# A change to a kernel

A Trainium2 kernel in Tile for eight cores. Each change is traced through the code before it is run; then its result is given, and at the end why.

## The inputs

From the reference program:

~~~python
D_MODEL = 1024
BATCH = 1
SEQ = 1024
DEPTH = 1
PLE_DIM = 256
GRID_W = 64
H_DIFF = 4
DH_DIFF = 64
DV_DIFF = 2 * DH_DIFF
H_NA = 8
DH_NA = 64
WIN_R = 8
WIN_C = 16
N_BUCKETS = 32
MAX_DIST = 128
Q_BLOCK = 128
W_A = H_DIFF * DV_DIFF
W_B = H_NA * DH_NA
D_MIX = W_A + W_B
SPLITS = (
    2 * H_DIFF * DH_DIFF,
    2 * H_DIFF * DH_DIFF,
    W_A,
    W_A,
    W_B,
    W_B,
    W_B,
    W_B,
)
D_IN = sum(SPLITS)
EPS = 1e-6
NEG = -1e30
kernel_name = "hybrid_diffattn_natten_encoder_layer"
_first_inputs = setup_float32
_narrow_inputs = setup_float32
~~~

The reference program's inputs, by name, type and shape, before any split over the cores:

~~~text
x: bfloat16 [1, 1024, 1024]
p: bfloat16 [1, 1, 1024, 256]
norm_g: bfloat16 [1, 1024]
w_in: bfloat16 [1, 1024, 4096]
w_out: bfloat16 [1, 1024, 1024]
q_norm_a: bfloat16 [1, 64]
k_norm_a: bfloat16 [1, 64]
lam_q1: bfloat16 [1, 64]
lam_k1: bfloat16 [1, 64]
lam_q2: bfloat16 [1, 64]
lam_k2: bfloat16 [1, 64]
subln_g: bfloat16 [1, 128]
t5_bias: bfloat16 [32, 4]
q_norm_b: bfloat16 [1, 64]
k_norm_b: bfloat16 [1, 64]
na_rpb: bfloat16 [1, 8, 15, 31]
w_ple_gate: bfloat16 [1, 1024, 1024]
w_ple_proj: bfloat16 [1, 256, 1024]
~~~

## The kernel

This version passes the check below.

~~~python
import ml_dtypes
import numpy as np
import concourse.bass as bass
import concourse.tile as tile
from concourse import mybir
from concourse.libnrt import PhysicalAddress, get_dma_mask_from_physical, logical_to_physical_core_id
from contextlib import ExitStack
F32 = mybir.dt.float32
BF16 = mybir.dt.bfloat16
F16 = mybir.dt.float16
ACT = mybir.ActivationFunctionType
ALU = mybir.AluOpType
GROUPS = [list(range(8))]
EPS = 1e-6
NEG = -1e30
BUCKET_STARTS = [
    (-1023, 15), (-90, 14), (-63, 13), (-45, 12), (-31, 11), (-22, 10), (-15, 9), (-11, 8),
    (-7, 7), (-6, 6), (-5, 5), (-4, 4), (-3, 3), (-2, 2), (-1, 1), (0, 0), (1, 17), (2, 18),
    (3, 19), (4, 20), (5, 21), (6, 22), (7, 23), (8, 24), (12, 25), (16, 26), (23, 27),
    (32, 28), (46, 29), (64, 30), (91, 31),
]
def input_shard_spec():
    return {
        "x": (None, ("core_a", "core_b", "hbm"), None),
        "p": (None, None, ("core_a", "core_b", "hbm"), None),
        "t5_bias": (None, ("core_a", "core_b")),
        "na_rpb": (None, ("core_a", "core_b", "hbm"), None, None),
    }
def _onehot():
    m = np.zeros((32, 2048), np.float32)
    rel = np.arange(2048) - 1024
    rel[0] = -1023
    bucket = np.zeros(2048, np.int64)
    for start, b in BUCKET_STARTS:
        bucket[rel >= start] = b
    m[bucket, np.arange(2048)] = 1.0
    return m
def _na_masks():
    col = np.zeros((128, 2, 40), np.float32)
    row = np.zeros((128, 12), np.float32)
    for ri in range(4):
        for ci in range(32):
            q = ri * 32 + ci
            for half, base in ((0, max(ci - 8, 0)), (1, min(ci, 24))):
                for cj in range(40):
                    if not base <= cj < base + 16:
                        col[q, half, cj] = NEG
            for j in range(12):
                if not 0 <= j - ri < 8:
                    row[q, j] = NEG
    return np.concatenate([col.reshape(128, 80), row], axis=1)
def kernel(tc, ins, outs):
    nc = tc.nc
    out = outs[0]
    x = ins["x"][0]
    w_in = ins["w_in"][0]
    w_out = ins["w_out"][0]
    w_gate = ins["w_ple_gate"][0]
    w_proj = ins["w_ple_proj"][0]
    p_in = ins["p"][0, 0]
    onehot_d = nc.inline_tensor(_onehot().astype(ml_dtypes.bfloat16), name="onehot")
    blk = np.kron(np.eye(2), np.ones((64, 64))).astype(np.float32)
    cst_d = nc.inline_tensor(np.concatenate([np.eye(128), blk, _na_masks()], axis=1).astype(ml_dtypes.bfloat16), name="cst_d")
    pid = nc.partition_id()
    head = pid // 2
    half = pid % 2
    LW = 1984
    l_dram = nc.dram_tensor("l_line", (128, LW), BF16)
    rpb_dram = nc.dram_tensor("rpb_line", (32, 560), BF16)
    with ExitStack() as es:
        cst = es.enter_context(tc.sbuf_pool(name="cst", bufs=1))
        wk = es.enter_context(tc.sbuf_pool(name="wk", bufs=2))
        ps = es.enter_context(tc.psum_pool(name="ps", bufs=2))
        nc.scalar.preload_act_table_set("natural_log_exp_and_others")
        def bank(shape, dt=F32, name="b"):
            return ps.tile(shape, dt, tag="b", bufs=4, name=name)
        def pair(shape, dt=F32, name="a"):
            return ps.tile(shape, dt, tag="a", bufs=2, name=name)
        wv = w_in.rearrange("(c p) n -> p c n", p=128)
        xr = cst.tile([128, 1024], BF16, name="xr")
        nc.sync.dma_start(out=xr[:], in_=x[:, :])
        grow = cst.tile([128, 1024], BF16, name="grow")
        nc.scalar.dma_start(out=grow[:], in_=ins["norm_g"][0:1, :].to_broadcast([128, 1024]))
        consts = cst.tile([128, 348], BF16, name="consts")
        nc.scalar.dma_start(out=consts[:], in_=cst_d[:, :])
        zrow = cst.tile([32, 64], BF16, name="zrow")
        nc.gpsimd.memset(zrow[:], 0.0)
        nc.gpsimd.dma_start(out=rpb_dram[:, 0:32], in_=zrow[:, 0:32])
        nc.gpsimd.dma_start(out=rpb_dram[:, 497:560], in_=zrow[:, 0:63])
        nc.gpsimd.dma_start(out=rpb_dram[:, 32:497], in_=ins["na_rpb"][0].rearrange("h a b -> h (a b)").to_broadcast([32, 465]))
        po = cst.tile([128, 256], BF16, name="po")
        nc.sync.dma_start(out=po[:], in_=p_in[:, :])
        wos = cst.tile([128, 1024], BF16, name="wos")
        wB = cst.tile([128, 8, 256], BF16, name="wB")
        wA = cst.tile([128, 8, 512], BF16, name="wA")
        for dst, src in ((0, 2048), (64, 2560), (128, 3072), (192, 3584)):
            nc.sync.dma_start(out=wB[:, :, dst:dst + 64], in_=wv[:, :, bass.ds(pid * 64 + src, 64)])
        KA, VA, QA, ZA = 0, 128, 256, 384
        onehot_b = cst.tile([32, 2048], BF16, tag="onehot", name="onehot_b")
        nc.gpsimd.dma_start(out=onehot_b[:], in_=onehot_d[:, :])
        t5_t = cst.tile([32, 1], BF16, name="t5_t")
        nc.gpsimd.dma_start(out=t5_t[:], in_=ins["t5_bias"][:, :])
        gvec = cst.tile([128, 4], BF16, name="gvec")
        for t, nm, lo in ((2, "q_norm_b", 0), (2, "k_norm_b", 64), (1, "k_norm_a", 0), (1, "k_norm_a", 64),
                          (0, "q_norm_a", 0), (0, "q_norm_a", 64)):
            nc.gpsimd.dma_start(out=gvec[lo:lo + 64, t:t + 1], in_=ins[nm][0].rearrange("(p o) -> p o", o=1))
        t4 = cst.tile([128, 12, 48], BF16, name="t4")
        for ri in range(4):
            off = 32 + (3 - ri) * 31 + 15 - 8
            rb = rpb_dram[0:1, off:off + 1]
            nc.sync.dma_start(out=t4[32 * ri:32 * ri + 32], in_=bass.AP(rb.tensor, rb.offset, [[559, 32], [31, 12], [1, 48]]))
        ident = consts[:, 0:128]
        blk_b = consts[:, 128:256]
        masks = consts[:, 256:348]
        eps_t = cst.tile([128, 1], F32, name="eps_t")
        nc.vector.memset(eps_t[:], EPS)
        epss_t = cst.tile([128, 1], F32, name="epss_t")
        nc.vector.memset(epss_t[:], EPS * 2.0 ** -80)
        sh_t = cst.tile([128, 1], F32, name="sh_t")
        nc.vector.memset(sh_t[:], float(-40 * np.log(2.0)))
        one_t = cst.tile([128, 1], F32, name="one_t")
        nc.vector.memset(one_t[:], 1.0)
        zero_t = cst.tile([128, 1], F32, name="zero_t")
        nc.vector.memset(zero_t[:], 0.0)
        ones_b = cst.tile([128, 640], BF16, name="ones_b")
        nc.vector.memset(ones_b[:], 1.0)
        qb = cst.tile([128, 1024], F16, name="qb")
        kb = cst.tile([128, 1024], F16, name="kb")
        ka = cst.tile([128, 2, 512], F16, name="ka")
        va = cst.tile([128, 8, 128], BF16, name="va")
        q1 = cst.tile([128, 512], F16, name="q1")
        q2 = cst.tile([128, 512], F16, name="q2")
        nc.vector.memset(qb[64:128, :], 0.0)
        nc.vector.memset(kb[64:128, :], 0.0)
        nc.vector.memset(q1[64:128, :], 0.0)
        nc.vector.memset(q2[0:64, :], 0.0)
        prn = [[cst.tile([128, 360 if t in (0, 3) else 480], BF16, name="prn%d%d" % (t, c)) for c in range(2)] for t in range(4)]
        for c in range(2):
            nc.gpsimd.memset(prn[0][c][:, 320:360], 0.0)
            nc.gpsimd.memset(prn[1][c][:, 440:480], 0.0)
            nc.gpsimd.memset(prn[2][c][:, 440:480], 0.0)
            nc.gpsimd.memset(prn[3][c][:, 0:40], 0.0)
        es.enter_context(tc.manual_schedule(engines={mybir.EngineType.PE, mybir.EngineType.Activation, mybir.EngineType.DVE, mybir.EngineType.Pool, mybir.EngineType.SP}))
        identh = cst.tile([128, 128], F16, name="identh")
        nc.vector.tensor_copy(identh[:], ident)
        xTab = cst.tile([128, 2, 8, 4, 128], F16, tag="xT", name="xTab")
        xTa, xTb = xTab[:, 0], xTab[:, 1]
        rstd = cst.tile([128, 1], F32, name="rstd")
        sqx = wk.tile([128, 1024], BF16, tag="prd0", name="sqx")
        nc.scalar.activation(sqx[:], xr[:], ACT.Square, bias=zero_t[:], accum_out=rstd[:])
        xg = wk.tile([128, 1024], F32, tag="nsd", name="xg")
        nc.vector.tensor_tensor(xg[:], xr[:], grow[:], ALU.mult)
        nc.scalar.activation(rstd[:], rstd[:], ACT.Ln, bias=eps_t[:], scale=1.0 / 1024)
        nc.scalar.activation(rstd[:], rstd[:], ACT.Exp, bias=zero_t[:], scale=-0.5)
        xs = [cst.tile([128, 512], F16, name="xs%d" % h) for h in range(2)]
        xn = [cst.tile([128, 4, 128], F16, name="xn%d" % h) for h in range(2)]
        nc.vector.tensor_scalar(xs[0][:], xg[:, 0:512], rstd[:, 0:1], None, ALU.mult)
        nc.scalar.activation(xs[1][:], xg[:, 512:1024], ACT.Copy, scale=rstd[:, 0:1])
        for h in range(2):
            pt = bank([128, 4, 128], F16, name="pt")
            for c in range(4):
                nc.tensor.transpose(pt[:, c, :], xs[h][:, 128 * c:128 * (c + 1)], identh[:])
            if h:
                nc.scalar.copy(xn[h][:], pt[:])
            else:
                nc.vector.tensor_copy(xn[h][:], pt[:])
        with tc.collective(replica_groups=GROUPS, shared_outs=[xTa, xTb], sems=2) as cc:
            ia = cc.remote_dma_broadcast_einops(xTa.rearrange("p r c t -> p r (c t)"), xn[0][:].rearrange("p c t -> p (c t)"), remote_sem=cc.sems[0], repeat="R p f -> S p R f")
            ib = cc.remote_dma_broadcast_einops(xTb.rearrange("p r c t -> p r (c t)"), xn[1][:].rearrange("p c t -> p (c t)"), remote_sem=cc.sems[1], repeat="R p f -> S p R f")
            cc.wait_inc(cc.sems[0], ia, acquire=[xTa])
            cc.wait_inc(cc.sems[1], ib, acquire=[xTb])
        for dst, src in ((KA, 512), (QA, 0), (VA, 1024), (ZA, 1536)):
            nc.gpsimd.dma_start(out=wA[:, :, dst:dst + 128], in_=wv[:, :, bass.ds(head * 128 + src, 128)])
        gsub = cst.tile([128, 1], BF16, name="gsub")
        nc.gpsimd.dma_start(out=gsub[:], in_=ins["subln_g"][0].rearrange("(p o) -> p o", o=1))
        lam_in = cst.tile([128, 4, 64], BF16, name="lam_in")
        for j, nm in enumerate(("lam_q1", "lam_k1", "lam_q2", "lam_k2")):
            nc.gpsimd.dma_start(out=lam_in[:, j, :], in_=ins[nm][0:1, :].to_broadcast([128, 64]))
        kv_block = tc.collective(replica_groups=GROUPS, shared_outs=[ka[:, 1, :], va[64:128]], sems=1, alternate_barrier_sems=True)
        kv = kv_block.__enter__()
        t5_b = cst.tile([32, 128], BF16, name="t5_b")
        nc.vector.tensor_copy(t5_b[:], t5_t[:].to_broadcast([32, 128]))
        lrow = cst.tile([128, 2048], BF16, tag="lrow", name="lrow")
        for j in range(4):
            lps = bank([128, 512], name="lps")
            nc.tensor.matmul(lps[:], lhsT=t5_b[:], rhs=onehot_b[:, 512 * j:512 * (j + 1)], start=True, stop=True)
            if j % 2:
                nc.scalar.copy(lrow[:, 512 * j:512 * (j + 1)], lps[:])
            else:
                nc.vector.tensor_copy(lrow[:, 512 * j:512 * (j + 1)], lps[:])
        woT = cst.tile([128, 8, 128], BF16, name="woT")
        xrT = cst.tile([128, 8, 128], BF16, name="xrT")
        pT = cst.tile([128, 2, 128], BF16, name="pT")
        def transposed(dst, src, n):
            tp = bank([128, n, 128], BF16, name="tp")
            for c in range(n):
                nc.tensor.transpose(tp[:, c, :], src[:, 128 * c:128 * (c + 1)], ident)
            nc.vector.tensor_copy(dst[:], tp[:])
        transposed(xrT, xr, 8)
        transposed(pT, po, 2)
        warm = bank([128, 512], name="warm")
        for _ in range(3):
            nc.tensor.matmul(warm[:], lhsT=ones_b[:, 0:128], rhs=ones_b[:, 128:640], start=True, stop=True)
        nc.sync.dma_start(out=l_dram[:, :], in_=lrow[:, bass.ds(64 - 64 * half, LW)])
        strip_n = cst.tile([128, 1792], BF16, tag="onehot", name="strip_n")
        strip = cst.tile([128, 1792], BF16, name="strip")
        for lo, off in ((0, 192), (64, 64 * LW + 64)):
            base = l_dram[0:1, 0:1]
            nc.sync.dma_start(out=strip_n[lo:lo + 64], in_=bass.AP(base.tensor, base.offset + off, [[LW - 1, 64], [1, 1792]]))
        nc.sync.dma_start(out=wos[:], in_=w_out[bass.ds(pid * 128, 128), :])
        wg = cst.tile([128, 8, 1024], BF16, tag="wg", name="wg")
        nc.sync.dma_start(out=wg[:], in_=w_gate.rearrange("(c p) n -> p c n", p=128))
        wp = cst.tile([128, 2, 1024], BF16, name="wp")
        wo = cst.tile([128, 8, 1024], BF16, name="wo")
        bias_na = cst.tile([128, 2, 2, 12, 40], BF16, name="bias_na")
        for c in range(2):
            o = 8 if c == 0 else 0
            nc.vector.tensor_tensor(bias_na[:, c, 0], t4[:, :, o:o + 40],
                                    masks[:, 40 * c:40 * c + 40].unsqueeze(1).to_broadcast([128, 12, 40]), ALU.add)
            nc.vector.tensor_tensor(bias_na[:, c, 1], bias_na[:, c, 0],
                                    masks[:, 80:92].unsqueeze(2).to_broadcast([128, 12, 40]), ALU.add)
        gs = cst.tile([128, 4], F32, name="gs")
        nc.vector.tensor_scalar(gs[:, 0:1], gvec[:, 0:1], 0.125, None, ALU.mult)
        nc.vector.tensor_copy(gs[:, 1:2], gvec[:, 1:2])
        nc.vector.tensor_scalar(gs[0:64, 2:3], gvec[0:64, 2:3], 0.125, None, ALU.mult)
        nc.vector.tensor_copy(gs[64:128, 2:3], gvec[64:128, 2:3])
        gqa8, gkaf, gqb8 = gs[:, 0:1], gs[:, 1:2], gs[:, 2:3]
        gsub8 = cst.tile([128, 1], F32, name="gsub8")
        def xTc(c):
            return (xTa if c < 4 else xTb), c % 4
        def xhalf(c, sh):
            t, cc_ = xTc(c)
            return t[:, 4 * sh:4 * sh + 4, cc_, :]
        def xown(c):
            t, cc_ = xTc(c)
            return t[:, :, cc_, bass.ds(half * 64, 64)]
        def acc(pp, w, col, rhs_of, cs):
            for c in cs:
                nc.tensor.matmul(pp, lhsT=w[:, c, col:col + 128], rhs=rhs_of(c), start=(c == 0), stop=(c == 7))
        vz = cst.tile([128, 1024], BF16, name="vz")
        zbs = cst.tile([64, 1024], BF16, name="zbs")
        zas = cst.tile([128, 512], F32, name="zas")
        vbn = cst.tile([128, 8, 2, 64], BF16, name="vbn")
        vst = cst.tile([64, 8, 2, 120], BF16, name="vst")
        vg = vz[0:64].rearrange("d (r c) -> d r c", c=64)
        CH = (0, 3, 6, 9, 4, 7, 10, 13)
        pq = [bank([128, 512], name="pq") for _ in range(2)]
        pv_ = [bank([128, 512], name="pv_") for _ in range(2)]
        HI, LO = range(0, 4), range(4, 8)
        for sh in range(2):
            acc(pq[sh][:], wB, 0, lambda c: xhalf(c, sh), HI)
        for sh in range(2):
            acc(pv_[sh][:], wB, 128, lambda c: xhalf(c, sh), HI)
        spb = [pair([128, 512], name="spb") for _ in range(2)]
        sqs = [wk.tile([128, 512], BF16, tag="sqn", name="sqn") for _ in range(2)]
        for sh in range(2):
            acc(pq[sh][:], wB, 0, lambda c: xhalf(c, sh), LO)
            nc.scalar.activation(sqs[sh][:], pq[sh][:], ACT.Square, bias=zero_t[:])
        for sh in range(2):
            acc(pv_[sh][:], wB, 128, lambda c: xhalf(c, sh), LO)
            nc.tensor.matmul(spb[sh][:], lhsT=blk_b, rhs=sqs[sh][:], start=True, stop=True)
            nc.vector.tensor_copy(vz[:, 512 * sh:512 * (sh + 1)], pv_[sh][:])
        def rsqrt(src, scale=1.0 / 64):
            rs = wk.tile([128, 512], F32, tag="rsn", name="rsn")
            nc.scalar.activation(rs[:], src, ACT.Ln, bias=eps_t[:], scale=scale)
            nc.scalar.activation(rs[:], rs[:], ACT.Exp, bias=zero_t[:], scale=-0.5)
            return rs
        def scaled(dst, pp, gv, rs, lo, hi, f=lambda a: a):
            nc.vector.scalar_tensor_tensor(dst, f(pp[lo:hi]), gv[lo:hi], f(rs[lo:hi]), ALU.mult, ALU.mult)
        for sh in range(2):
            rs = rsqrt(spb[sh][:])
            for c in range(2):
                dst = qb[0:64].rearrange("d (t c r w) -> d t c r w", t=4, c=2, r=4)[:, 2 * sh:2 * sh + 2, c]
                scaled(dst, pq[sh], gqb8, rs, 0, 64, lambda a: a.rearrange("d (t r c w) -> d t r c w", t=2, c=2, r=4)[:, :, :, c])
            scaled(kb[0:64, 512 * sh:512 * (sh + 1)], pq[sh], gqb8, rs, 64, 128)
        for k, r in enumerate(CH):
            for c in range(2):
                nc.gpsimd.tensor_copy(vst[:, k, c].rearrange("d (r c) -> d r c", c=40), vg[:, r:r + 3, 24 * c:24 * c + 40])
        yb = cst.tile([64, 1024], BF16, name="yb")
        kg = kb[:].rearrange("d (r c) -> d r c", c=64)
        ROWS = ((0, 8, 4, 0, (0, 1, 2), 0), (0, 11, 0, 1, (0, 1, 2, 3), 0),
                (4, 15, 0, 1, (4, 5, 6, 7), 0), (8, 16, 0, 0, (5, 6, 7), 40))
        N = [{} for _ in range(4)]
        def na_scores(t):
            lo, hi, jr, kind, chunks, lead = ROWS[t]
            nk = (hi - lo) * 40
            sp = pair([128, 2, 512], name="sna")
            N[t]["sp"] = sp
            for c in range(2):
                nc.tensor.matmul(sp[:, c, 0:nk].rearrange("q (r c) -> q r c", c=40),
                                 lhsT=qb[:, 256 * t + 128 * c:256 * t + 128 * c + 128],
                                 rhs=kg[:, lo:hi, 24 * c:24 * c + 40], start=True, stop=True)
        def na_soft(t):
            lo, hi, jr, kind, chunks, lead = ROWS[t]
            nr = hi - lo
            nk = nr * 40
            l = wk.tile([128, 2], F32, tag="lna", name="lna")
            for c in range(2):
                ns = wk.tile([128, 440], F32, tag="nsna", name="nsna")
                mx = wk.tile([128, 1], F32, tag="mxna", name="mxna")
                nc.vector.tensor_tensor_reduce(out=ns[:, 0:nk], in0=N[t]["sp"][:, c, 0:nk],
                                               in1=bias_na[:, c, kind, jr:jr + nr, :].rearrange("q r c -> q (r c)"),
                                               scale=-1.0, scalar=3e38, op0=ALU.add, op1=ALU.min, accum_out=mx[:])
                nc.scalar.activation(prn[t][c][:, lead:lead + nk], ns[:, 0:nk], ACT.Exp, bias=mx[:], scale=-1.0, accum_out=l[:, c:c + 1])
            N[t]["l"] = l
        def na_diag(t):
            rl = wk.tile([128, 2], F32, tag="rlna", name="rlna")
            nc.vector.reciprocal(rl[:], N[t]["l"][:])
            dg = wk.tile([128, 2, 128], BF16, tag="dgna", name="dgna")
            for c in range(2):
                nc.gpsimd.tensor_scalar(dg[:, c, :], ident, rl[:, c:c + 1], None, ALU.mult)
            N[t]["dg"] = dg
        def na_flip(t):
            nch = len(ROWS[t][4])
            pts = wk.tile([128, 2, 4, 128], BF16, tag="ptsna", name="ptsna")
            for c in range(2):
                ptp = bank([128, 4, 128], name="ptna")
                for j in range(nch):
                    nc.tensor.matmul(ptp[0:120, j, :], lhsT=prn[t][c][:, 120 * j:120 * j + 120], rhs=N[t]["dg"][:, c, :], start=True, stop=True)
                if c:
                    nc.scalar.copy(pts[0:120, c, 0:nch, :], ptp[0:120, 0:nch, :])
                else:
                    nc.vector.tensor_copy(pts[0:120, c, 0:nch, :], ptp[0:120, 0:nch, :])
            N[t]["pts"] = pts
        def na_av(t):
            chunks = ROWS[t][4]
            if t % 2 == 0:
                N[0]["op"] = bank([64, 2, 2, 128], name="ona")
            op = N[0]["op"]
            for c in range(2):
                for j, k in enumerate(chunks):
                    nc.tensor.matmul(op[:, c, t % 2, :], lhsT=vbn[0:120, k, c, :], rhs=N[t]["pts"][0:120, c, j, :], start=(j == 0), stop=(j == len(chunks) - 1))
        def na_out(t):
            for c in range(2):
                yv = yb[:].rearrange("d (r c) -> d r c", c=64)[:, 4 * t:4 * t + 8, 32 * c:32 * c + 32]
                zv = zbs[:].rearrange("d (r c) -> d r c", c=64)[:, 4 * t:4 * t + 8, 32 * c:32 * c + 32]
                nc.vector.tensor_tensor(yv, N[0]["op"][:, c].rearrange("d t (r c) -> d (t r) c", c=32), zv, ALU.mult)
        def b_values(g):
            pvt = bank([128, 4, 2, 64], BF16, name="pvt")
            for j in range(4):
                for c in range(2):
                    nc.tensor.transpose(pvt[0:120, j, c, :], vst[:, 4 * g + j, c], ident[0:64, 0:64])
            nc.vector.tensor_copy(vbn[0:120, 4 * g:4 * g + 4], pvt[0:120])
        def silu(dst, src, lo, hi, n, dt):
            zc = wk.tile([128, n], dt, tag="zc", name="zc")
            (nc.gpsimd if dt == BF16 else nc.vector).tensor_scalar(zc[lo:hi], src, -60.0, None, ALU.max)
            e = wk.tile([128, n], F32, tag="nsd", name="se")
            nc.scalar.activation(e[lo:hi], zc[lo:hi], ACT.Exp, bias=zero_t[lo:hi], scale=-1.0)
            nc.scalar.activation(e[lo:hi], e[lo:hi], ACT.Ln, bias=one_t[lo:hi])
            nc.scalar.activation(e[lo:hi], e[lo:hi], ACT.Exp, bias=zero_t[lo:hi], scale=-1.0)
            nc.gpsimd.tensor_tensor(dst, zc[lo:hi], e[lo:hi], ALU.mult)
        VP = {}
        def va_mm():
            VP["p"] = bank([128, 512], name="pv")
            acc(VP["p"][:], wA, VA, xown, range(8))
        def va_mid():
            VP["t"] = wk.tile([128, 512], BF16, tag="at", name="vaT")
            nc.scalar.copy(VP["t"][:], VP["p"][:])
        def va_flip():
            VP["f"] = bank([64, 8, 128], BF16, name="pvf")
            for j in range(8):
                nc.tensor.transpose(VP["f"][:, j, :], VP["t"][:, 64 * j:64 * (j + 1)], ident)
        def va_out():
            nc.scalar.copy(va[0:64], VP["f"][:])
        K = {}
        def ka_mm():
            K["p"] = bank([128, 512], name="pka")
            acc(K["p"][:], wA, KA, xown, range(8))
        def ka_sq():
            K["sq"] = wk.tile([128, 512], BF16, tag="sqn", name="sqk")
            nc.scalar.activation(K["sq"][:], K["p"][:], ACT.Square, bias=zero_t[:])
        def ka_sum():
            K["sp"] = bank([128, 512], name="spk")
            nc.tensor.matmul(K["sp"][:], lhsT=blk_b, rhs=K["sq"][:], start=True, stop=True)
        def ka_rs():
            K["rs"] = rsqrt(K["sp"][:])
        def ka_out():
            scaled(ka[:, 0, :], K["p"], gkaf, K["rs"], 0, 128)
        def strip_order():
            sn = strip_n[:].rearrange("p (m x) -> p m x", x=128)
            so = strip[:].rearrange("p (m x) -> p m x", x=128)
            nc.gpsimd.tensor_copy(so[:, :, 0:64], sn[:, :, bass.ds(64 * half, 64)])
            nc.gpsimd.tensor_copy(so[:, :, 64:128], sn[:, :, bass.ds(64 - 64 * half, 64)])
        def send_kv():
            for arm in tc.SwitchCoreId([mybir.EngineType.Pool], n=128):
                src = arm.pa.phys
                dst = logical_to_physical_core_id(arm.logical ^ 1)
                pa = PhysicalAddress.from_phys(dst)
                mask = get_dma_mask_from_physical(src, dst)
                for o_, i_ in ((ka[:, 1, :], ka[:, 0, :]), (va[64:128], va[0:64])):
                    kv.remote_dma(o_, i_, remote_sem=kv.sems[0], pid=pa.pnc, routing_id=pa.rid, dma_engine_mask=mask)
                inc = 2 * bin(get_dma_mask_from_physical(dst, src)).count("1")
                kv.wait_inc(kv.sems[0], inc, acquire=[ka[:, 1, :], va[64:128]])
            kv_block.__exit__(None, None, None)
            nc.gpsimd.dma_start(out=wp[:], in_=w_proj.rearrange("(c p) n -> p c n", p=128))
            nc.gpsimd.dma_start(out=wo[:], in_=w_out.rearrange("(c p) n -> p c n", p=128))
        def qa_mm():
            K["q"] = bank([128, 512], name="pqa")
            acc(K["q"][:], wA, QA, xown, range(8))
        def qa_sq():
            K["qsq"] = wk.tile([128, 512], BF16, tag="sqn", name="sqq")
            nc.scalar.activation(K["qsq"][:], K["q"][:], ACT.Square, bias=zero_t[:])
        def qa_sum():
            K["qs"] = bank([128, 512], name="spq")
            nc.tensor.matmul(K["qs"][:], lhsT=blk_b, rhs=K["qsq"][:], start=True, stop=True)
        def qa_rs():
            K["qr"] = rsqrt(K["qs"][:])
        def qa_out():
            scaled(q1[0:64], K["q"], gqa8, K["qr"], 0, 64)
            scaled(q2[64:128], K["q"], gqa8, K["qr"], 64, 128)
        def za_mm():
            K["z"] = bank([128, 512], name="pza")
            acc(K["z"][:], wA, ZA, xown, range(8))
        def za_silu():
            silu(zas[:], K["z"][:], 0, 128, 512, F32)
        def zb_silu():
            silu(zbs[:], vz[64:128, :], 64, 128, 1024, BF16)
        rbc = cst.tile([128, 4, 128], BF16, name="rbc")
        rb_ = cst.tile([64, 8, 128], BF16, name="rb_")
        def send_yb():
            with tc.collective(replica_groups=GROUPS, shared_outs=[rb_[:]], sems=1) as cc:
                i2 = cc.remote_dma_broadcast_einops(rb_[:], yb[:].rearrange("d (s f) -> d s f", s=8), remote_sem=cc.sems[0], rearrange="R p S f -> S p R f")
                cc.wait_inc(cc.sems[0], i2, acquire=[rb_[:]])
            rv = rb_[:].rearrange("d (h e) f -> d h e f", e=2)
            nc.sync.dma_start(out=rbc[0:64], in_=rv[:, :, 0])
            nc.sync.dma_start(out=rbc[64:128], in_=rv[:, :, 1])
        neglam = cst.tile([128, 1], F32, name="neglam")
        def lam_all():
            nc.vector.tensor_scalar(gsub8[:], gsub[:], 0.8, None, ALU.mult)
            lp = cst.tile([128, 2], F32, name="lp")
            for j in range(2):
                scr = wk.tile([128, 64], F32, tag="lamscr", name="lamscr")
                nc.vector.tensor_tensor_reduce(out=scr[:], in0=lam_in[:, 2 * j, :], in1=lam_in[:, 2 * j + 1, :], scale=1.0, scalar=0.0,
                                               op0=ALU.mult, op1=ALU.add, accum_out=lp[:, j:j + 1])
            le = cst.tile([128, 2], F32, name="le")
            nc.scalar.activation(le[:], lp[:], ACT.Exp, bias=zero_t[:])
            nc.vector.tensor_sub(neglam[:], le[:, 1:2], le[:, 0:1])
            nc.vector.tensor_scalar(neglam[:], neglam[:], 0.2, None, ALU.subtract)
            nc.vector.tensor_scalar(neglam[:], neglam[:], 2.0 ** 96, -2.0 ** 96, ALU.min, ALU.max)
        ya = cst.tile([128, 512], BF16, name="ya")
        D = [{} for _ in range(4)]
        def d_qk(i, m):
            D[i]["sp", m] = pair([128, 1024], name="sd")
            for j in range(2):
                nc.tensor.matmul(D[i]["sp", m][:, 512 * j:512 * (j + 1)], lhsT=(q1, q2)[m][:, 128 * i:128 * (i + 1)], rhs=ka[:].rearrange("p s (m j) -> p m s j", j=64)[:, 4 * j:4 * j + 4], start=True, stop=True)
        def d_max(i, m):
            d = D[i]
            if m == 0:
                d["l"] = wk.tile([128, 2], F32, tag="ld", name="ld")
                d["pr"] = [None, None]
            d["ns", m] = wk.tile([128, 1024], F32, tag="nsd", name="nsd")
            d["mx", m] = wk.tile([128, 1], F32, tag="mxd", name="mxd")
            nc.vector.tensor_tensor_reduce(out=d["ns", m][:], in0=d["sp", m][:], in1=strip[:, 768 - 256 * i:1792 - 256 * i],
                                           scale=-1.0, scalar=3e38, op0=ALU.add, op1=ALU.min, accum_out=d["mx", m][:])
        def d_exp(i, m):
            d = D[i]
            pr = wk.tile([128, 1024], BF16, tag="prd%d" % m, name="prd")
            nc.scalar.activation(pr[:], d["ns", m][:], ACT.Exp, bias=d["mx", m][:], scale=-1.0, accum_out=d["l"][:, m:m + 1])
            d["pr"][m] = pr
        def d_diag(i):
            d = D[i]
            rl = wk.tile([128, 2], F32, tag="rld", name="rld")
            nc.vector.reciprocal(rl[:], d["l"][:])
            d["dg"] = []
            for m in range(2):
                dg = wk.tile([128, 128], BF16, tag="dgd%d" % m, name="dgd")
                if m:
                    nc.gpsimd.tensor_scalar(dg[:], ident, rl[:, m:m + 1], neglam[:, 0:1], ALU.mult, ALU.mult)
                else:
                    nc.gpsimd.tensor_scalar(dg[:], ident, rl[:, m:m + 1], None, ALU.mult)
                d["dg"].append(dg)
            d["at"] = wk.tile([128, 8, 128], BF16, tag="at", name="at")
        def d_flip(i, g):
            d = D[i]
            d["pt", g] = bank([128, 4, 128], name="ptd")
            for j in range(4):
                kc = 4 * g + j
                for m in range(2):
                    nc.tensor.matmul(d["pt", g][:, j, :], lhsT=d["pr"][m][:, 128 * kc:128 * (kc + 1)], rhs=d["dg"][m][:], start=(m == 0), stop=(m == 1))
        def d_ev(i, g, eng):
            d = D[i]
            if eng:
                nc.vector.tensor_copy(d["at"][:, 4 * g:4 * g + 4, :], d["pt", g][:])
            else:
                nc.scalar.copy(d["at"][:, 4 * g:4 * g + 4, :], d["pt", g][:])
        O = {}
        def d_av(i):
            if i % 2 == 0:
                O["o", i // 2] = bank([128, 512], name="o")
            for kc in range(8):
                nc.tensor.matmul(O["o", i // 2][:, 128 * (i % 2):128 * (i % 2) + 128], lhsT=va[:, kc, :], rhs=D[i]["at"][:, kc, :], start=(kc == 0), stop=(kc == 7))
        def d_sq(h):
            O["sq", h] = wk.tile([128, 256], BF16, tag="sqs", name="sqs")
            nc.scalar.activation(O["sq", h][:], O["o", h][:, 0:256], ACT.Square, bias=zero_t[:], scale=2.0 ** -40)
        def d_norm(h):
            sl = slice(256 * h, 256 * (h + 1))
            o, sp = O["o", h][:, 0:256], O["o", h][:, 256:512]
            nc.tensor.matmul(sp, lhsT=ones_b[:, 0:128], rhs=O["sq", h][:], start=True, stop=True)
            rs = wk.tile([128, 256], F32, tag="rss", name="rss")
            nc.scalar.activation(rs[:], sp, ACT.Ln, bias=epss_t[:], scale=1.0 / 128)
            nc.scalar.activation(rs[:], rs[:], ACT.Exp, bias=sh_t[:], scale=-0.5)
            zm = wk.tile([128, 256], F32, tag="zm", name="zm")
            nc.vector.scalar_tensor_tensor(zm[:], sp, 2.0 ** 48, zas[:, sl], ALU.is_lt, ALU.mult)
            nc.vector.scalar_tensor_tensor(zm[:], o, gsub8[:, 0:1], zm[:], ALU.mult, ALU.mult)
            nc.vector.tensor_tensor(ya[:, sl], zm[:], rs[:], ALU.mult)
        wogs = cst.tile([128, 1024], BF16, name="wogs")
        wog = cst.tile([128, 8, 1024], BF16, tag="xT", name="wog")
        SL = (slice(0, 512), slice(512, 1024))
        def side_wog(n):
            pw = bank([128, 512], name="pw")
            for c in range(8):
                nc.tensor.matmul(pw[:], lhsT=woT[:, c, :], rhs=wg[:, c, SL[n]], start=(c == 0), stop=(c == 7))
            if n:
                nc.scalar.copy(wogs[:, SL[n]], pw[:])
            else:
                nc.vector.tensor_copy(wogs[:, SL[n]], pw[:])
        gx = cst.tile([128, 1024], BF16, name="gx")
        def side_gx(n):
            px = bank([128, 512], name="px")
            for c in range(8):
                nc.tensor.matmul(px[:], lhsT=xrT[:, c, :], rhs=wg[:, c, SL[n]], start=(c == 0), stop=(c == 7))
            if n:
                nc.scalar.copy(gx[:, SL[n]], px[:])
            else:
                nc.vector.tensor_copy(gx[:, SL[n]], px[:])
        def send_wog():
            with tc.collective(replica_groups=GROUPS, shared_outs=[wog[:]], sems=1) as cc:
                inc = cc.remote_dma_broadcast_einops(wog[:], wogs[:], remote_sem=cc.sems[0], repeat="R p f -> S p R f")
                cc.wait_inc(cc.sems[0], inc, acquire=[wog[:]])
        strip_order()
        ka_mm()
        ka_sq()
        na_scores(0)
        va_mm()
        ka_sum()
        ka_rs()
        va_mid()
        na_soft(0)
        na_scores(1)
        ka_out()
        va_flip()
        qa_mm()
        va_out()
        send_kv()
        na_diag(0)
        na_soft(1)
        na_scores(2)
        qa_sq()
        b_values(0)
        na_flip(0)
        qa_sum()
        qa_rs()
        za_mm()
        na_diag(1)
        na_soft(2)
        qa_out()
        na_scores(3)
        na_flip(1)
        b_values(1)
        zb_silu()
        na_soft(3)
        na_av(0)
        na_av(1)
        na_diag(2)
        d_qk(0, 0)
        d_qk(0, 1)
        na_flip(2)
        d_max(0, 0)
        d_exp(0, 0)
        na_diag(3)
        na_out(0)
        lam_all()
        d_qk(1, 0)
        na_flip(3)
        d_max(0, 1)
        d_exp(0, 1)
        na_av(2)
        na_av(3)
        d_qk(1, 1)
        na_out(2)
        transposed(woT, wos, 8)
        za_silu()
        send_yb()
        for i in range(4):
            if i < 3:
                d_max(i + 1, 0)
                d_exp(i + 1, 0)
            d_diag(i)
            if i < 2:
                d_qk(i + 2, 0)
            if i < 3:
                d_max(i + 1, 1)
            if i == 0:
                side_wog(0)
            if i == 1:
                side_wog(1)
                send_wog()
            if i >= 1 and i < 3:
                side_gx(i - 1)
            d_flip(i, 0)
            d_ev(i, 0, 0)
            d_flip(i, 1)
            d_ev(i, 1, 1)
            if i < 2:
                d_qk(i + 2, 1)
            if i < 3:
                d_exp(i + 1, 1)
            if i == 2:
                d_norm(0)
            d_av(i)
            if i == 1:
                d_sq(0)
        pj = [bank([128, 512], name="pj%d" % n) for n in range(2)]
        for n in range(2):
            for c in range(2):
                nc.tensor.matmul(pj[n][:], lhsT=pT[:, c, :], rhs=wp[:, c, SL[n]], start=(c == 0), stop=(c == 1))
        d_sq(1)
        d_norm(1)
        pg = pair([128, 2, 512], name="pg")
        pout = pair([128, 2, 512], name="pout")
        for n in range(2):
            nc.tensor.matmul(pout[:, n, :], lhsT=ident, rhs=xr[:, SL[n]], start=True, stop=False)
            for h in range(4):
                nc.tensor.matmul(pout[:, n, :], lhsT=rbc[:, h, :], rhs=wo[:, 4 + h, SL[n]], start=False, stop=False)
            nc.tensor.matmul(pg[:, n, :], lhsT=ident, rhs=gx[:, SL[n]], start=True, stop=False)
            for h in range(4):
                nc.tensor.matmul(pg[:, n, :], lhsT=rbc[:, h, :], rhs=wog[:, 4 + h, SL[n]], start=False, stop=False)
        ra = cst.tile([128, 8, 64], BF16, name="ra")
        with tc.collective(replica_groups=GROUPS, shared_outs=[ra[:]], sems=1) as cc:
            i1 = cc.remote_dma_broadcast_einops(ra[:], ya[:].rearrange("p (s f) -> p s f", s=8), remote_sem=cc.sems[0], rearrange="R p S f -> S p R f")
            cc.wait_inc(cc.sems[0], i1, acquire=[ra[:]])
        every_t = cst.tile([128, 2, 8, 512], BF16, tag="wg", name="every")
        every = [every_t[:, n] for n in range(2)]
        ots = [cst.tile([128, 512], BF16, name="ot%d" % n) for n in range(2)]
        for n in range(2):
            for h in range(4):
                nc.tensor.matmul(pg[:, n, :], lhsT=ra[:, 2 * h:2 * h + 2, :], rhs=wog[:, h, SL[n]], start=False, stop=(h == 3))
            for h in range(4):
                nc.tensor.matmul(pout[:, n, :], lhsT=ra[:, 2 * h:2 * h + 2, :], rhs=wo[:, h, SL[n]], start=False, stop=(h == 3))
            e = wk.tile([128, 512], F32, tag="rsn", name="e")
            nc.scalar.activation(e[:], pg[:, n, :], ACT.Sigmoid, bias=zero_t[:])
            nc.vector.tensor_tensor(e[:], e[:], pj[n][:], ALU.mult)
            nc.vector.tensor_tensor(ots[n][:], e[:], pout[:, n, :], ALU.add)
        ov = out[0].rearrange("(r p) f -> p r f", r=8)
        with tc.collective(replica_groups=GROUPS, shared_outs=[every[0], every[1]], sems=2) as cc:
            for arm in tc.SwitchCoreId([mybir.EngineType.Pool, mybir.EngineType.SP], n=128):
                rank = arm.logical % 8
                src = arm.pa.phys
                dst = logical_to_physical_core_id(arm.logical - rank)
                pa = PhysicalAddress.from_phys(dst)
                mask = get_dma_mask_from_physical(src, dst)
                for n in range(2):
                    cc.remote_dma(every[n][:, rank, :], ots[n][:], remote_sem=cc.sems[n], pid=pa.pnc, routing_id=pa.rid, dma_engine_mask=mask)
                if rank == 0:
                    total = sum(bin(get_dma_mask_from_physical(logical_to_physical_core_id(arm.logical + r), src)).count("1") for r in range(8))
                    for n in range(2):
                        cc.wait_inc(cc.sems[n], total, acquire=[every[n]])
                    for n in range(2):
                        nc.sync.dma_start(out=ov[:, :, SL[n]], in_=every[n])
~~~

## The check

Each version is built for the chip and then run in the instruction-level simulator with its race detector on. The run must end, and the outputs must be finite and agree with the reference within bounds. A version can fail by a data race, a semaphore race, a deadlock, NaN or inf, wrong values, a read of memory that it has not written, or a refusal by the build. The simulator fills memory that was never written with NaN and refuses most reads of bytes that still belong to an earlier tile. Tile gives a tile its slot at its first write; tiles of one tag take their slots in the order in which the code first writes them, while other ready work may be reordered; a deadlock over slots is found when the kernel is built.

## Change 1, to the kernel above

~~~diff
--- before.py
+++ after.py
@@ -308,7 +308,7 @@
             nc.vector.reciprocal(rl[:], N[t]["l"][:])
             dg = wk.tile([128, 2, 128], BF16, tag="dgna", name="dgna")
             for c in range(2):
-                nc.gpsimd.tensor_scalar(dg[:, c, :], ident, rl[:, c:c + 1], None, ALU.mult)
+                nc.vector.tensor_scalar(dg[:, c, :], ident, rl[:, c:c + 1], None, ALU.mult)
             N[t]["dg"] = dg
         def na_flip(t):
             nch = len(ROWS[t][4])
@@ -465,9 +465,9 @@
             for m in range(2):
                 dg = wk.tile([128, 128], BF16, tag="dgd%d" % m, name="dgd")
                 if m:
-                    nc.gpsimd.tensor_scalar(dg[:], ident, rl[:, m:m + 1], neglam[:, 0:1], ALU.mult, ALU.mult)
+                    nc.vector.tensor_scalar(dg[:], ident, rl[:, m:m + 1], neglam[:, 0:1], ALU.mult, ALU.mult)
                 else:
-                    nc.gpsimd.tensor_scalar(dg[:], ident, rl[:, m:m + 1], None, ALU.mult)
+                    nc.vector.tensor_scalar(dg[:], ident, rl[:, m:m + 1], None, ALU.mult)
                 d["dg"].append(dg)
             d["at"] = wk.tile([128, 8, 128], BF16, tag="at", name="at")
         def d_flip(i, g):
@@ -534,53 +534,53 @@
         va_mm()
         ka_sum()
         ka_rs()
+        na_scores(1)
         va_mid()
         na_soft(0)
-        na_scores(1)
         ka_out()
         va_flip()
         qa_mm()
         va_out()
         send_kv()
+        na_soft(1)
         na_diag(0)
-        na_soft(1)
         na_scores(2)
         qa_sq()
         b_values(0)
         na_flip(0)
+        na_diag(1)
         qa_sum()
         qa_rs()
-        za_mm()
-        na_diag(1)
         na_soft(2)
-        qa_out()
         na_scores(3)
         na_flip(1)
+        qa_out()
+        za_mm()
         b_values(1)
+        na_av(0)
+        na_soft(3)
+        na_diag(2)
+        na_av(1)
+        d_qk(0, 0)
         zb_silu()
-        na_soft(3)
-        na_av(0)
-        na_av(1)
-        na_diag(2)
-        d_qk(0, 0)
-        d_qk(0, 1)
         na_flip(2)
         d_max(0, 0)
+        na_diag(3)
+        d_qk(0, 1)
         d_exp(0, 0)
-        na_diag(3)
-        na_out(0)
+        na_av(2)
+        na_flip(3)
         lam_all()
-        d_qk(1, 0)
-        na_flip(3)
         d_max(0, 1)
         d_exp(0, 1)
-        na_av(2)
+        d_qk(1, 0)
+        na_out(0)
+        za_silu()
         na_av(3)
         d_qk(1, 1)
         na_out(2)
+        send_yb()
         transposed(woT, wos, 8)
-        za_silu()
-        send_yb()
         for i in range(4):
             if i < 3:
                 d_max(i + 1, 0)
@@ -590,13 +590,6 @@
                 d_qk(i + 2, 0)
             if i < 3:
                 d_max(i + 1, 1)
-            if i == 0:
-                side_wog(0)
-            if i == 1:
-                side_wog(1)
-                send_wog()
-            if i >= 1 and i < 3:
-                side_gx(i - 1)
             d_flip(i, 0)
             d_ev(i, 0, 0)
             d_flip(i, 1)
@@ -605,6 +598,12 @@
                 d_qk(i + 2, 1)
             if i < 3:
                 d_exp(i + 1, 1)
+            if i == 0:
+                side_wog(0)
+                side_wog(1)
+                send_wog()
+            if i == 1 or i == 2:
+                side_gx(i - 1)
             if i == 2:
                 d_norm(0)
             d_av(i)
~~~

### Trace

1. Hunks, in order.
 - `na_diag`: `dg` (tag `dgna`) moves from Pool to VectorE.
 - `d_diag`: both `dgd` writes make the same move.
 - Prologue calls reordered: PSUM tags `a` (2 slots) and `b` (4), wk tags `nsd`, `ptsna`, `lna`, `dgna`, and the Python entry `N[0]["op"]`. `send_yb` now precedes `transposed(woT, ...)`.
 - Loop: `side_wog`, `send_wog` and `side_gx` move behind the flips; both `side_wog` calls fall in trip 0.

2. Are the moved diag operands legal? `ident` is bf16 SBUF [128,128]; `rl[:, c:c + 1]` and `neglam[:, 0:1]` are F32 [128,1] scalars of one dtype. The Trainium skill's VectorE page allows per-partition scalars and wants two of them to share a dtype. `reciprocal` writes `rl` just before on the same engine, and Tile supplies the semaphore. `neglam` comes from `lam_all`, ahead of the loop. Closed.

3. Tag `a`. First writes run spb0, spb1, sna0, sna1, sna2, sna3, sd00, sd01, sd10, sd11. Does early `na_scores(1)` starve? It needs spb1, read by the second `rsqrt` before `strip_order()`. sna2 needs sna0, freed by `na_soft(0)`; sna3 needs sna1, freed by `na_soft(1)`; sd00 and sd01 need sna2 and sna3, and `na_soft(3)` precedes both. sd10 needs sd00 (`d_max(0, 0)`) and sd11 needs sd01 (`d_max(0, 1)`), each issued earlier. No cycle.

4. Tag `b`. pka, pv, spk and pvf fill four; pqa follows `ka_out`. At `qa_sum`, pqa is live and the pvt and two ptna tiles have evacuations issued earlier. At `na_flip(1)`, pqa stays live until `qa_out` and spq ends at `qa_rs`, leaving room for two ptna. `pza` then lives until `za_silu`. At `na_flip(2)`: pza, the first ona and two ptna make four at most. At `na_av(2)` a fresh ona can take a ptna slot after its copy. No deadlock shows here.

5. wk tags. `ptsna`: flip0, flip1, av0, av1, flip2, av2, flip3, av3; each third tile finds its predecessor consumed. `lna`: soft2 needs diag0, soft3 needs diag1, both earlier. `nsd`: xg, se(zb), nsd00, nsd01, se(za), nsd10; the readers, `d_exp` and the Pool multiplies among them, stand earlier in their queues. Closed.

6. Loop. Trip 0: two ptd banks evacuated by `d_ev`, then pw twice, then `o`. Trip 1: two ptd, px, and `o` held. Trip 2: px, then `d_norm(0)` on `o`. `wog` (tag `xT`) needs the last xTab reader, `za_mm`, which is earlier. `send_yb` follows `na_out(2)`, the last writer of `yb`. These fit.

7. `na_av(2)` now precedes `na_out(0)`. Which tile does `na_out(0)` read? `na_av` has `if t % 2 == 0: N[0]["op"] = bank([64, 2, 2, 128], name="ona")`. Both t=0 and t=2 rebind the same entry. The new calls run `na_av(0)`, `na_av(1)`, ..., `na_av(2)`, ..., `na_out(0)`, `na_av(3)`, `na_out(2)`. `na_out` evaluates `N[0]["op"][:, c]` when called, so `na_out(0)` names the second tile. The first ona gets no reader.

8. What is written in that second tile then? `na_av(2)` writes `op[:, c, t % 2, :]`, that is t index 0 for c=0 and 1. Index 1 belongs to `na_av(3)`, issued afterwards, which Tile orders behind this read as write-after-read. `na_out(0)` reads `.rearrange("d t (r c) -> d (t r) c", c=32)`, both t indices: 256 F32 columns per c, of which columns 128 to 255 of each c are unwritten in this tile. All four `b` slots carried full 2 KiB tiles before (pq, pv_), so those bytes belong to an earlier tile. Nothing can supply them: `na_av(3)` follows the call.

9. Further effect: even the written half is t=2 data going into `yb` rows of t=0, so rows 0 to 7 would be wrong as well. That comes after the read itself.

10. Weighing: steps 3 to 6 show no slot cycle, so the build should get through. The read in step 8 happens on every schedule and core, at `na_out(0)`, before any output comparison. The forecast is a refused read of another tile's bytes, with wrong values behind it.

Verdict before the run: it reads memory that it has not written, or goes out of bounds (chance of passing: 2 in 100).

### Result

The version read memory that it had not written, or went out of bounds.

~~~text
concourse.bass_interp.WorkerFailure: Worker process crashed during simulation: 1 (exit code 1), 2 (exit code 1), 3 (exit code 1), 4 (exit code 1), 5 (exit code 1), 6 (exit code 1), 7 (exit code 1), 8 (exit code 1)
Worker 1 raised RuntimeError: Attempt to read data for psum tensor ona_994 (id: 38) accessed memory that's potentially conflicting with
- ona_928 (line 76, id: 33)
(The other workers' errors are in this exception's `raised`, and on stderr.)
~~~

## Trying a fix

Steps 7 and 8 found this fault. ona_994 (id 38) is the second ona, wrongly read by `na_out(0)`; ona_928 (line 76, id: 33) is the first, whose bytes still fill the unwritten t index 1. The repair tried here calls `na_out(0)` before `na_av(2)` rebinds `N[0]["op"]`.

~~~diff
--- before.py
+++ after.py
@@ -569,4 +569,5 @@
         d_qk(0, 1)
         d_exp(0, 0)
+        na_out(0)
         na_av(2)
         na_flip(3)
@@ -575,5 +576,4 @@
         d_exp(0, 1)
         d_qk(1, 0)
-        na_out(0)
         za_silu()
         na_av(3)
~~~

`na_out(0)` now names the first ona, filled by `na_av(0)` and `na_av(1)`, and `zb_silu` has already been called for `zbs`. `na_out(2)` then finds both halves of the second. Tag b holds at most pza, one ona and two ptna at `na_flip(3)`, so no slot cycle appears. The remaining risk is a fault in the moved loop sends that the crash hid; the slot order recounted there is sound, so a pass is likely. Chance of passing: 90 in 100.

The patched version passed the check.

The run confirms that one moved call cures the fault: `na_out(0)` now reads the tile that `na_av(0)` and `na_av(1)` filled. The patched version was not run on a chip. It gives up only the late place that the change chose for `na_out(0)`; the diag moves, the other reordering and the loop stay. The shared key `N[0]["op"]` remains and is safe only in such a call order.

## Why change 1 failed

The rule is Python binding at call time, read from the code: `N[0]["op"]` names the tile bound by the latest `na_av` with an even `t`, so each `na_out` must be called before the next such binding. Before the change the shared key was protected by call order alone, since `na_out(0)` preceded `na_av(2)`.

On a chip the result would be wrong too: rows 0 to 3 of `yb` would be built from t=2 data, and rows 4 to 7 from whatever the bank still held (not run).

The trace in hindsight. The forecast was right, by the right cause: steps 7 and 8 decided it and hold, and the run bears out step 8's "those bytes belong to an earlier tile".

Step 9's conclusion that "rows 0 to 7 would be wrong as well" is false: the written half, the t=2 data, covers rows 0 to 3 only. Rows 4 to 7 come from the unwritten half. The message names the first ona, ona_928, as the tile whose bytes lie there. Both tiles have one layout, and `na_av(2)` leaves t index 1 alone, so in that slot index 1 would still hold the output of `na_av(1)`, which is the data that rows 4 to 7 need. That half is an invalid read that depends on which tile last held the slot; it does not show that those rows are wrong.

Steps 3 to 6 found no slot cycle. The failing version reached simulation, so its build found none, and the patched version, which differs in the place of one call, passed.

To carry over. When calls to helper functions are reordered, check each dictionary entry that two calls rebind: a reader moved past the second binding names the newer tile, not the one its producer wrote.
